# A change to a kernel

A Trainium2 kernel in raw Bass. Each change is traced through the code before it is run; then its result is given, and at the end why.

## The inputs

From the reference program:

~~~python
D_MODEL = 1024
BATCH = 1
SEQ = 256
DEPTH = 1
D_MIX = D_MODEL
N_MIXERS = 4
GROUP_W = D_MIX // N_MIXERS
HEAD_DIM = 64
N_HEADS_GROUP = GROUP_W // HEAD_DIM
QK_SCALE = HEAD_DIM ** -0.5
POOL_WINDOWS = (2, 4, 8, 16)
POOL_CH = GROUP_W // len(POOL_WINDOWS)
MAX_WINDOW = 16
RWKV_DECAY_LORA = 64
RWKV_A_LORA = 64
RWKV_GATE_LORA = 128
RWKV_COLS = 3 * GROUP_W + RWKV_DECAY_LORA + RWKV_A_LORA + RWKV_GATE_LORA
RWKV_GN_EPS = 64e-5
GLA_GATE_LORA = 16
GLA_GATE_TAU = 16.0
GLA_COLS = 4 * GROUP_W + GLA_GATE_LORA
CHUNK = 64
D_IN = GROUP_W + 4 * GROUP_W + RWKV_COLS + GLA_COLS
D_FF = 2816
NORM_EPS = 1e-6
GATE_FLOOR = 1e-30
DEPTH_2 = 2
GRID_W = 64
NA_HEADS = 16
NA_HEAD_DIM = D_MODEL // NA_HEADS
NA_WIN_H = 8
NA_WIN_W = 16
MLA_HEADS = 16
MLA_Q_LORA = D_MODEL // 4
MLA_KV_LORA = D_MODEL // 8
MLA_NOPE = 64
MLA_ROPE = 32
MLA_V = 64
ROPE_THETA = 10000.0
Q_BLOCK = 128
FFN_DIM = 2816
N_EXPERTS = 8
TOP_K = 2
EXPERT_DIM = 1792
_drawn_inputs = setup_inputs
def setup_inputs(seed=0):
    out = dict(first_inputs(seed))
    for name, value in second_inputs(seed + 1).items():
        if name != "x":
            out[name + "_2"] = value
    return out
def setup_inputs(seed=0):
    import zlib
    import numpy as np
    out = dict(_drawn_inputs(seed))
    spreads = {}
    factors = {'pool_b': 6.183,
     'rwkv_k_k': 3.78,
     'rwkv_ln_b': 8.0,
     'na_rpb_2': 4.934,
     'mla_q_norm_2': 8.0,
     'mla_kv_norm_2': 8.0,
     'final_norm_2': 5.563}
    for name, (base, spread) in spreads.items():
        noise = np.random.default_rng([zlib.crc32(name.encode()), seed]).standard_normal(out[name].shape)
        drawn = base * np.exp(spread * noise) if base else spread * noise
        out[name] = __import__('jax').numpy.asarray(drawn.astype(out[name].dtype))
    for name, factor in factors.items():
        out[name] = (out[name] * factor).astype(out[name].dtype)
    return out
~~~

## The kernel

This version passes the check below. Parts that the changes do not touch are left out, as marked.

~~~python
from contextlib import ExitStack
import numpy as np
import concourse.bass as bass
from concourse import mybir
F32 = mybir.dt.float32
F32R = mybir.dt.float32r
BF16 = mybir.dt.bfloat16
U32 = mybir.dt.uint32
ALU = mybir.AluOpType
ACT = mybir.ActivationFunctionType
AX_X = mybir.AxisListType.X
P = 128
T = 256
D = 1024
KT = D // P
NB = T // P
CW = 256
CHUNK = KT * CW
FFN_UNITS = 2816 // CW
EXPERTS = 8
EXPERT_UNITS = 1792 // CW
G = 256
GT = G // P
HD = 64
# ... lines 25 to 27 left out
MIX_TILES = 26
GLA_LORA = 16
ADA_W = 384
ADA_UNITS = 2 * 6 * D // ADA_W
MODS = 6 * KT
AH = 16
GRID = 64
ROWS = T // GRID
# ... lines 36 to 41 stand in the diff
    ("norm_ffn1", KT), ("norm_mix", KT), ("norm_ffn2", KT), ("norm_final", KT), ("pool_b", GT),
    ("pool_scale", GT), ("hgrn_lb_logits", GT), ("hgrn_norm", GT), ("rwkv_mu", 8), ("rwkv_w0", GT),
    ("rwkv_a0", GT), ("rwkv_k_k", GT), ("rwkv_k_a", GT), ("rwkv_r_k", GT), ("rwkv_ln_w", GT),
    ("rwkv_ln_b", GT), ("gla_b", GT), ("gla_norm", GT), ("c_2", KT), ("b_ada_2", 2 * MODS),
    ("mla_q_norm_2", GT), ("mla_kv_norm_2", 1), ("final_norm_2", KT),
]
NVEC = sum(n for _, n in VECTORS)
# ... lines 49 to 51 left out
def shape_constants():
# ... lines 53 to 70 left out
    first = np.clip(q - WIN_W // 2, 0, GRID - WIN_W)
# ... lines 72 to 80 left out
    turn = np.zeros((P, P))
    for i in range(ROPE // 2):
        a, b = HD + 2 * i, HD + 2 * i + 1
        turn[b, a], turn[a, b] = -1.0, 1.0
# ... lines 85 to 89 left out
    def pack(parts):
        at, where = 0, {}
# ... lines 92 to 96 left out
class Lane:
    def __init__(self, sem):
        self.sem, self.n, self.queue, self.seen = sem, 0, [], {}
    def mark(self):
        return (self.sem, self.n)
    def wait(self, *marks):
        for m in marks:
            if m is None:
                continue
            sem, value = m
            if value > 0 and self.seen.get(sem.name, 0) < value:
                self.seen[sem.name] = value
                self.queue.append(lambda e, s=sem, v=value: e.wait_ge(s, v))
    def step(self, make, *after):
        self.wait(*after)
        self.n += 1
        self.queue.append(lambda e: make(e).then_inc(self.sem, 1))
        return self.mark()
    def plain(self, make):
        self.queue.append(make)
    def loop(self, first, end, body):
        def run(e):
            with e.Fori(first, end) as i:
                body(e, i)
# ... lines 121 to 124 left out
def build_program(nc, a, out):
    (_, MAIN), (_, ATT) = shape_constants()
    stack = ExitStack()
    with stack:
        def sb(name, shape, dt=F32, ctx=stack):
            return ctx.enter_context(nc.sbuf_tensor("sb_" + name, shape, dt))
        def sem(name):
            return stack.enter_context(nc.semaphore(name))
        bank = [stack.enter_context(nc.psum_tensor(f"bank{i}", [P, 512], F32)) for i in range(8)]
        pe, act, dve, pool, sp = (Lane(sem("done_" + n)) for n in ("pe", "act", "dve", "pool", "sp"))
        raw = [sb(f"raw{s}", [P, CHUNK]) for s in range(3)]
        whi = [sb(f"whi{s}", [P, CHUNK], F32R) for s in range(3)]
        wlo = [sb(f"wlo{s}", [P, CHUNK], F32R) for s in range(3)]
        x = sb("x", [P, KT, T])
        xn = sb("xn", [P, KT, T])
        xhi = sb("xhi", [P, KT, T], F32R)
        xlo = sb("xlo", [P, KT, T], F32R)
# ... lines 142 to 144 left out
        sil = sb("sil", [P, 2, T])
        ada_raw = sb("ada_raw", [P, KT, ADA_W])
        ada_acc = sb("ada_acc", [P, ADA_W])
        cact = sb("cact", [P, KT])
        mod = sb("mod", [P, 2, MODS])
# ... lines 150 to 155 stand in the diff
            return cst[p0:p1, at:at + n]
        def V(name, i=0, p0=0, p1=P):
            return vec[p0:p1, VEC[name] + i:VEC[name] + i + 1]
        ident, ones = C("ident"), C("ones")
        def dma(lane, dst, src, name, *after):
            s = sem("in_" + name)
# ... lines 162 to 169 stand in the diff
        got_x = dma(act, x[:, :, :], a["x"], "x")
        got_vec = dma(act, vec[:, :], a["vec"], "vec")
        got_cst = dma(act, cst[:, :], a["cst"], "cst")
        for l in (pe, act, dve, pool):
            l.wait(got_vec, got_cst)
        m_zero = pool.step(lambda e: e.memset(zero[:, :], 0.0))
# ... lines 176 to 186 stand in the diff
            dve.plain(lambda e, s=s: e.sem_inc(s_lo[s], 1))
        def load(e, s, n, src):
            e.wait_ge(s_lo[s], n + 1)
            e.dma_start(raw[s][:, :], src).then_inc(s_raw[s], 16)
        def high(e, s, n):
            e.wait_ge(s_raw[s], 16 * n + 16)
            e.wait_ge(s_used[s], n + 1)
            e.activation(whi[s][:, :], raw[s][:, :], ACT.Copy).then_inc(s_hi[s], 1)
# ... lines 195 to 200 stand in the diff
            e.matmul(dst, wh, xl, start=False, stop=False, skip_group_check=skip)
            return e.matmul(dst, wl, xh, start=False, stop=last, skip_group_check=skip)
        def wtile(s, at):
# ... lines 204 to 234 stand in the diff
            for k in range(0, KT, 2):
                mh = act.step(lambda e, k=k: e.activation(xhi[:, k:k + 2, :], xn[:, k:k + 2, :], ACT.Copy),
                              *(m[k:k + 2] if isinstance(m, list) else (m,)))
                ml = dve.step(lambda e, k=k: e.tensor_tensor(xlo[:, k:k + 2, :], xn[:, k:k + 2, :],
                                                             xhi[:, k:k + 2, :], ALU.subtract), mh)
                parts += [ml, ml]
            return parts
        s_silu, s_mult, s_hhi, s_hlo = sem("silu_done"), sem("mult_done"), sem("h_high"), sem("h_low")
        s_ada_raw, s_ada, s_chain, s_adr = sem("ada_landed"), sem("ada_partial"), sem("ada_chain"), sem("ada_summed")
        s_ctmp = sem("h_before_weighting")
        for l, s in ((pe, s_adr), (dve, s_ada), (act, s_silu), (dve, s_mult), (dve, s_hlo)):
# ... lines 246 to 258 stand in the diff
                load(e, B_, b0[B_] + j, w[j, 1])
            def sp_ada(e, j):
                e.wait_ge(s_ada, ada_first + j + 1)
                e.dma_start(ada_raw[:, :, :], a["ada"][ada_first + j]).then_inc(s_ada_raw, 16)
            def sp_down(e, j):
                load(e, C_, b0[C_] + j, w[j, 2])
            def a_hhi(e, j):
                e.wait_ge(s_mult, u0 + j + 2)
                e.wait_ge(s_used[C_], b0[C_] + j + 1)
                e.activation(hhi[:, :, :], h[:, :, :], ACT.Copy).then_inc(s_hhi, 1)
            def a_silu(e, j):
                e.wait_ge(s_used[A_], b0[A_] + j + 2)
                e.wait_ge(s_mult, u0 + j + 1)
                e.activation(sil[:, :, :], GATE[:, :], ACT.Silu).then_inc(s_silu, 1)
            def v_hlo(e, j):
                e.wait_ge(s_hhi, u0 + j + 1)
                e.tensor_tensor(hlo[:, :, :], h[:, :, :], hhi[:, :, :], ALU.subtract).then_inc(s_hlo, 1)
            def v_mult(e, j):
                e.wait_ge(s_used[B_], b0[B_] + j + 2)
                e.wait_ge(s_hlo, u0 + j + 1)
                e.wait_ge(s_silu, u0 + j + 2)
                if weight is None:
                    e.tensor_tensor(h[:, :, :], sil[:, :, :], UP[:, :], ALU.mult).then_inc(s_mult, 1)
                else:
                    e.tensor_tensor(h[:, :, :], sil[:, :, :], UP[:, :], ALU.mult).then_inc(s_ctmp, 1)
                    e.wait_ge(s_ctmp, j + 1)
                    e.tensor_tensor(h[:, :, :], h[:, :, :], weight(j), ALU.mult).then_inc(s_mult, 1)
            def v_ada(e, j):
                e.wait_ge(s_ada_raw, 16 * (ada_first + j) + 16)
                e.wait_ge(s_adr, ada_first + j + 1)
                c0 = (ada_first + j) * (KT - 1)
                e.tensor_scalar(ada_acc[:, :], ada_raw[:, 0, :], cact[:, 0:1], None, ALU.mult).then_inc(s_chain, 1)
                for k in range(1, KT):
                    e.wait_ge(s_chain, c0 + k)
                    e.scalar_tensor_tensor(ada_acc[:, :], ada_raw[:, k, :], cact[:, k:k + 1], ada_acc[:, :],
                                           ALU.mult, ALU.add).then_inc(s_ada if k == KT - 1 else s_chain, 1)
            def p_ada(e, j):
                e.wait_ge(s_ada, ada_first + j + 2)
                for i in range(ADA_W // P):
                    l = e.matmul(MODP[:, bass.ds((ada_first + j) * (ADA_W // P) + i, 1)],
                                 ada_acc[:, i * P:(i + 1) * P], ones[:, 0:1], start=True, stop=True)
                l.then_inc(s_adr, 1)
            def p_gate(e, j, s, dst, free_sem, parts=None):
                e.wait_ge(s_lo[s], b0[s] + j + 2)
                e.wait_ge(free_sem, u0 + j + 1)
                for m in range(CW // P):
                    for k in range(KT):
                        if parts is not None and m == 0:
                            e.wait_ge(*parts[k])
                        l = product(e, dst[:, m * T:(m + 1) * T], wtile(s, k * CW + m * P),
                                    (xhi[:, k, :], xlo[:, k, :]), k == 0, k == KT - 1)
                l.then_inc(s_used[s], 1)
            def p_down(e, j):
                e.wait_ge(s_lo[C_], b0[C_] + j + 2)
# ... lines 313 to 318 left out
                l.then_inc(s_used[C_], 1)
# ... lines 320 to 324 left out
            def act_body(e, j, more=True):
                a_hhi(e, j - 1)
                high(e, C_, b0[C_] + j - 1)
                a_silu(e, j)
                if more:
                    high(e, A_, b0[A_] + j + 1)
                    high(e, B_, b0[B_] + j + 1)
# ... lines 332 to 351 stand in the diff
                sp.plain(lambda e: sp_ada(e, 0))
            sp.plain(lambda e: sp_down(e, 0))
            sp.loop(1, n - 1, sp_body)
# ... lines 355 to 427 stand in the diff
            for b in range(4):
                r += 2 * [dve.step(lambda e, b=b: e.scalar_tensor_tensor(
                    x[:, 2 * b:2 * b + 2, :], bank[b][:, :].rearrange("p (k t) -> p k t", k=2), 0.5,
                    x[:, 2 * b:2 * b + 2, :], ALU.mult, ALU.add), m)]
            return r
        def add_gated(gate, m):
            return [dve.step(lambda e, k=k: e.scalar_tensor_tensor(
                x[:, k, :], bank[k // 2][:, (k % 2) * T:(k % 2 + 1) * T], gate(k), x[:, k, :],
                ALU.mult, ALU.add), m) for k in range(KT)]
        def add_chunks(gate):
            def evac(c, b, m):
                r = None
                for i in range(2):
                    k = 2 * c + i
                    src = b[:, i * T:(i + 1) * T]
                    if gate is None:
                        r = dve.step(lambda e, k=k, src=src: e.tensor_tensor(x[:, k, :], src, x[:, k, :], ALU.add), m)
                    else:
                        r = dve.step(lambda e, k=k, src=src: e.scalar_tensor_tensor(
                            x[:, k, :], src, gate(k), x[:, k, :], ALU.mult, ALU.add), m)
# ... lines 448 to 460 stand in the diff
        mx = [dve.step(lambda e, k=k: e.scalar_tensor_tensor(x[:, k, :], x[:, k, :], V("norm_final", k),
                                                             rstd[:, 0, :], ALU.mult, ALU.mult), mm)
              for k in range(KT)]
        def take_mod(layer, pieces):
            b = VEC["b_ada_2"] + layer * MODS
            mt = dve.step(lambda e: e.tensor_tensor(mod[:, layer, :], MODP[:, layer * MODS:(layer + 1) * MODS],
                                                    vec[:, b:b + MODS], ALU.add), (s_adr, pieces + 1))
# ... lines 468 to 470 left out
            return mt
        def M(layer, part):
            return lambda k: mod[:, layer, part * KT + k:part * KT + k + 1]
        mt = take_mod(0, 2 * FFN_UNITS)
# ... lines 475 to 481 stand in the diff
        mx = latent(env, M(1, 2), m)
        m = norm(M(1, 4), M(1, 3), mx)
        with ExitStack() as ctx:
            comb, mc = router(env, ctx, m[-1])
# ... lines 486 to 492 stand in the diff
        stored = []
        for k in range(KT):
            m = dve.step(lambda e, k=k: e.scalar_tensor_tensor(xn[:, k, :], x[:, k, :], V("final_norm_2", k),
                                                               rstd[:, 0, :], ALU.mult, ALU.mult), mm)
            if k % 4 == 3:
                stored.append(dma(sp, out[:, k - 3:k + 1, :], xn[:, k - 3:k + 1, :], f"stored{k}", m))
        sp.wait(*stored)
        with nc.Block() as block:
            for lane, attach in ((sp, block.sync), (act, block.scalar), (dve, block.vector),
                                 (pe, block.tensor), (pool, block.gpsimd)):
                def run(e, lane=lane):
                    for item in lane.queue:
                        item(e)
                attach(run)
def token_mixer(env, m_in):
    a, sb, bank, pe, act, dve, pool = (env[n] for n in ("a", "sb", "bank", "pe", "act", "dve", "pool"))
# ... lines 509 to 515 stand in the diff
        g2 = sb("g2", [P, G], ctx=outer)
        gw2 = sb("gw2", [GLA_LORA, G], ctx=outer)
        wga = sb("wga", [P, KT, GLA_LORA], ctx=outer)
        ga = sb("ga", [GLA_LORA, T], ctx=outer)
# ... lines 520 to 531 stand in the diff
            src = b[:, :].rearrange("p (k t) -> p k t", k=2)
# ... lines 533 to 539 stand in the diff
        mga = act.step(lambda e: e.activation(ga[:, :], bank[3][0:GLA_LORA, 0:T], ACT.Copy), mga)
        meet()
        ready = list(em) + [mga]
        for l in (pe, act, dve, pool):
            l.wait(*ready, *w_lora, *w_pool)
        def TT(lane, o, i0, i1, op, *after):
            return lane.step(lambda e: e.tensor_tensor(o, i0, i1, op), *after)
        def TS(lane, o, i0, s1, s2, op0, op1, *after):
# ... lines 548 to 594 left out
        def gated_attention(q, k, g, vt, dst, *after):
            with ExitStack() as c2:
# ... lines 597 to 610 left out
                for n, w in enumerate(levels):
                    e_, pair = ex[n % 2], n % 2
                    if w:
# ... lines 614 to 622 left out
                        wait = (m4, m5)
                    else:
                        kk_, qq_, wait = kf, qf, tuple(after)
                    for hh in range(MH):
                        hp, ti = hh % 2 * HD, hh // 2 * T
                        bk = bank[2 * pair + hh % 2]
                        if w < P:
                            for blk in range(NB):
                                o = bk[:, (hh // 2) * T + blk * P:(hh // 2) * T + (blk + 1) * P]
                                mm = MM(o, kk_[hp:hp + HD, ti + blk * P:ti + (blk + 1) * P],
                                        qq_[hp:hp + HD, ti + blk * P:ti + (blk + 1) * P], True, True,
                                        *wait, m_cp[pair])
                        else:
                            o = bk[:, (hh // 2) * P:(hh // 2 + 1) * P]
                            mm = MM(o, kk_[hp:hp + HD, ti:ti + P], qq_[hp:hp + HD, ti + P:ti + 2 * P],
                                    True, True, *wait, m_cp[pair])
# ... lines 639 to 664 left out
        dve.wait(pool.step(lambda e: e.memset(unit[:, :], 1.0)))
        gate = sb("gate", [P, GT, T], ctx=outer)
# ... lines 667 to 677 left out
        m1 = dve.step(lambda e: e.reciprocal(lbs[:, 2:4], lbs[:, 0:2]), m0)
        m1 = TT(dve, lbs[:, 0:2], lbs[:, 0:2], lbs[:, 2:4], ALU.mult, m1)
        m1 = TT(dve, lbs[:, 4:6], lbs[:, 0:2], lbs[:, 0:2], ALU.subtract, m1)
# ... lines 681 to 687 left out
        m1 = TS(dve, gate[:, :, :], hf, 1e-30, None, ALU.max, None, mf)
# ... lines 689 to 693 left out
        mr = inv_root(rstd[:, 0, :], bank[6][:, 0:T], 1.0 / G, EPS, ms)
# ... lines 695 to 697 left out
        def head_rstd(dst, src, scale, eps, *after):
            m = AC(tmp[:, :, :], src, ACT.Square, *after)
            for i in range(GT):
                m2 = MM(bank[6][:, i * T:(i + 1) * T], C("headsum"), tmp[:, i, :], True, True, m)
            return inv_root(dst, bank[6][:, :].rearrange("p (k t) -> p k t", k=2), scale, eps, m2)
# ... lines 703 to 716 left out
        mr = head_rstd(rstd[:, :, :], gq, 1.0 / HD, EPS, mo)
# ... lines 718 to 721 left out
        with ExitStack() as c3:
# ... lines 723 to 726 left out
            qr = sb("qr", [P, GT, 2, T], ctx=c3)
# ... lines 728 to 745 left out
            for i in range(GT):
                mc = dve.step(lambda e, i=i: e.tensor_tensor_scan(cum[:, i, :], C("chunkkeep"), gate[:, i, :], 0.0,
# ... lines 748 to 797 left out
            mc_ = sb("mc", [P, NCH, HD], ctx=c3)
            qq = sb("qq", [P, T], ctx=c3)
            oo = sb("oo", [P, GT, T], ctx=c3)
# ... lines 801 to 805 left out
            for ti in range(GT):
# ... lines 807 to 809 left out
                for n, (hh, blk) in enumerate(probs):
                    if n == 2:
                        pe.wait(m[-1])
# ... lines 813 to 835 left out
                for w in (2, 4, 8, 16, 32):
                    if w == 2:
                        ml = TT(pool, akt[:, :, :], abt[:, :, :], bc4(C("level2")), ALU.mult, m_abt, mz)
                    for n in range(4):
                        mx = MM(bank[0][:, n * P:(n + 1) * P], akt[:, n, :], inv[:, n, :], True, True, ml, m_i, m_abt)
                    if w < 32:
                        ml = TT(pool, akt[:, :, :], abt[:, :, :], bc4(C(f"level{2 * w}")), ALU.mult, mx)
                    mx = AC(xx[:, :, :], b3(0), ACT.Copy, mx, m_it)
# ... lines 844 to 863 left out
                for c in (0, 2, 1):
                    if c == 1:
                        pe.wait(m2)
# ... lines 867 to 892 left out
                m1 = AC(oo[:, ti, :], bank[2][:, 0:T], ACT.Copy, mo_)
                m2 = TT(dve, oo[:, ti, RCHUNK:], bank[6][:, RCHUNK:T], oo[:, ti, RCHUNK:], ALU.add, m1, mm_)
                meet()
            for i in range(GT):
# ... lines 897 to 903 stand in the diff
                m_rwkv = TT(dve, r[:, i, :], oo[:, i, :], y[:, 4 + i, :], ALU.mult, m1)
            meet()
# ... lines 906 to 912 stand in the diff
    step, n = ap.ap[-1]
    return bass.AP(tensor=ap.tensor, offset=ap.offset + step * (n - 1), ap=[*ap.ap[:-1], [-step, n]])
def attend(env, ctx, tag, scores, values, scale, bias, m_ready, order=None):
    sb, bank, pe, act, dve, pool = (env[n] for n in ("sb", "bank", "pe", "act", "dve", "pool"))
    ident, y = env["ident"], env["xn"]
    s = [env["h"], env["sil"], sb(f"s2_{tag}", [P, NB, T], ctx=ctx)]
    pt = [env["rstd"], sb(f"pt_{tag}", [P, NB, T], ctx=ctx)]
    mx = sb(f"mx_{tag}", [P, AH, 4], ctx=ctx)
    m_exp, m_nrm, m_pv, m_tr, m_out = {}, {}, {}, {}, {}
    m_sread, m_tread = {}, {}
    def softmax(i):
# ... lines 924 to 936 left out
        m1 = dve.step(lambda e: e.tensor_scalar(mx[:, i, 0:2], mx[:, i, 0:2], -scale, None, ALU.mult), m1)
        m_sread[i] = m1
        for q in range(NB):
            m2 = act.step(lambda e, q=q: e.activation(sb_[:, q, :], src[:, q, :], ACT.Exp, bias=mx[:, i, q:q + 1],
                                                      scale=scale, accum_out=mx[:, i, 2 + q:3 + q]),
# ... lines 942 to 978 left out
def neighbourhood(env, gate, m_in):
    a, sb, bank, act, dve, pool = (env[n] for n in ("a", "sb", "bank", "act", "dve", "pool"))
    dma, meet, linear = (env[n] for n in ("dma", "meet", "linear"))
# ... lines 982 to 988 stand in the diff
        bias = sb("na_bias", [P, NB, AH, ROWS, GRID], ctx=ctx)
        win = sb("na_win", [P, GRID], ctx=ctx)
        rpb = a["rpb"]
        width = 2 * GRID - 1
        got = []
        for qr in range(ROWS):
# ... lines 995 to 1004 stand in the diff
                    bias[:, b, j], bias[:, b, j],
                    win[:, :].rearrange("p (r c) -> p r c", r=1).broadcast_to([P, ROWS, GRID]), ALU.add), *got)
        def evac_qk(c, b, m):
            dst = (q if c < 4 else k)[:, 2 * (c % 4):2 * (c % 4) + 2, :]
            src = b[:, :].rearrange("p (k t) -> p k t", k=2)
            if c < 4:
                dst, src = backwards(dst.rearrange("p k (r c) -> p (k r) c", c=GRID)), \
                    src.rearrange("p k (r c) -> p (k r) c", c=GRID)
            return dve.step(lambda e: e.tensor_scalar(dst, src, QK_SCALE if c < 4 else 1.0, None, ALU.mult), m)
# ... lines 1014 to 1030 stand in the diff
    a, sb, bank, pe, act, dve, pool = (env[n] for n in ("a", "sb", "bank", "pe", "act", "dve", "pool"))
    dma, meet, linear, V, y = (env[n] for n in ("dma", "meet", "linear", "V", "xn"))
# ... lines 1033 to 1054 stand in the diff
                for k_ in range(KT):
                    m = pe.step(lambda e, o=o, at=at, n=n, k_=k_: e.matmul(
                        o, wd[:, k_, at:at + n], y[:, k_, :], start=k_ == 0, stop=k_ == KT - 1), gd, m_in[-1])
            m1 = act.step(lambda e: e.activation(lat[:, 0:2, :], bank[0][:, :].rearrange("p (k t) -> p k t", k=2),
                                                 ACT.Copy), m)
            m2 = act.step(lambda e: e.activation(lat[:, 2, :], bank[1][:, 0:T], ACT.Copy), m)
            m3 = dve.step(lambda e: e.tensor_copy(kr[0:ROPE, :], bank[2][0:ROPE, 0:T]), m)
            meet()
        for l in (pe, dve, act, pool):
            l.wait(*got)
        ms = square_sum(lambda k_: lat[:, k_, :], 2, bank[3][:, 0:T], m1)
        mr = inv_root(rstd[:, 0, :], bank[3][:, 0:T], 1.0 / QL, EPS, ms)
# ... lines 1067 to 1070 left out
        mr = inv_root(rstd[:, 1, :], bank[3][:, T:2 * T], 1.0 / P, EPS, ms)
# ... lines 1072 to 1078 left out
        m1 = dve.step(lambda e: e.tensor_tensor(kr[rp, :], bank[2][rp, 0:T], A("cos", None, HD, QH), ALU.mult), m)
        m2 = dve.step(lambda e: e.tensor_tensor(k[rp, 0, :], bank[2][rp, T:2 * T], A("sin", None, HD, QH), ALU.mult), m)
        m1 = dve.step(lambda e: e.tensor_tensor(kr[rp, :], kr[rp, :], k[rp, 0, :], ALU.add), m1, m2)
# ... lines 1082 to 1097 left out
        for i in range(AH // 2):
# ... lines 1099 to 1116 left out
            two = lambda z: z.rearrange("p (n t) -> p n t", n=1).broadcast_to([ROPE, 2, T])
            m1 = pool.step(lambda e, qs=qs: e.tensor_tensor(qs[rp], qs[rp], two(A("cos", None, HD, QH)), ALU.mult), m)
            m2 = dve.step(lambda e, tb=tb, i=i: e.tensor_tensor(
                env["h"][rp, :, :], tb[rp, :].rearrange("p (h t) -> p h t", h=2), two(A("sin", None, HD, QH)),
                ALU.mult), m, mt_.get(i - 1))
            mt_[i] = dve.step(lambda e, qs=qs: e.tensor_tensor(qs[rp], qs[rp], env["h"][rp, :, :], ALU.add), m1, m2)
        meet()
# ... lines 1124 to 1144 stand in the diff
                                                     wr[:, k, :], start=k == 0, stop=k == KT - 1), got, m_in)
    m = dve.step(lambda e: e.tensor_copy(pr[:, :, :], bank[0][:, 0:NB * E].rearrange("p (b e) -> p b e", b=NB)), m)
    wide = lambda z: z.rearrange("p (b n) -> p b n", n=1).broadcast_to([P, NB, E])
    def TT(o, i0, i1, op, *after):
        return dve.step(lambda e: e.tensor_tensor(o, i0, i1, op), *after)
    m = dve.step(lambda e: e.reduce_max(st[:, :], pr[:, :, :], AX_X), m)
    m = TT(pr[:, :, :], pr[:, :, :], wide(st[:, :]), ALU.subtract, m)
# ... lines 1152 to 1160 left out
        m1 = TT(gt[:, b], other, own, ALU.is_gt, m)
        m2 = TT(eq[:, b], other, own, ALU.is_equal, m)
        m2 = TT(eq[:, b], eq[:, b], C("earlier").rearrange("p (e j) -> p e j", e=E), ALU.mult, m2)
# ... lines 1164 to 1168 left out
    for i in range(E):
# ... lines 1170 to 1174 left out
        if i % 2:
            mc = dve.step(lambda e, i=i, bk=bk: e.tensor_copy(
# ... lines 1177 to 1181 left out
def ffn_chunks(w_in, w_out):
    f = w_out.shape[0]
    down = w_out.reshape(f // CW, 2, P, D).transpose(0, 2, 1, 3).reshape(-1, P, CHUNK)
    return np.stack([column_chunks(w_in[:, :f]), column_chunks(w_in[:, f:]), down], axis=1)
def layout(inp):
    g = {k: np.asarray(v) for k, v in inp.items()}
    (main, _), (att, _) = shape_constants()
    tiles = lambda w: w.reshape(-1, P, w.shape[-1]).transpose(1, 0, 2)
    vec = np.concatenate([g[n].reshape(-1, P).T for n, _ in VECTORS], axis=1)
    w_in = g["w_in"][0]
# ... lines 1192 to 1201 left out
        "w_in": column_chunks(w_in[:, :MIX_TILES * P]), "w_in_ga": tiles(w_in[:, MIX_TILES * P:]),
# ... lines 1203 to 1208 left out
        "mla_down": tiles(g["mla_w_down_2"][0]), "mla_uq": tiles(g["mla_w_uq_2"][0]),
        "mla_ukv": g["mla_w_ukv_2"][0], "mla_o": column_chunks(g["mla_w_o_2"][0]),
        "router": tiles(g["moe_w_router_2"][0]),
    }
def kernel(**inputs):
# ... lines 1214 to 1222 left out
    got = r.results[0]["out"]
    return np.ascontiguousarray(got.transpose(2, 1, 0).reshape(1, T, D))
~~~

## The check

Each version is built for the chip and then run in the instruction-level simulator with its race detector on. The run must end, and the outputs must be finite and agree with the reference within bounds. A version can fail by a data race, a semaphore race, a deadlock, NaN or inf, wrong values, a read of memory that it has not written, or a refusal by the build. The simulator fills memory that was never written with NaN and refuses most reads of bytes that still belong to an earlier tile.

## Change 1, to the kernel above

~~~diff
--- before.py
+++ after.py
@@ -36,6 +36,7 @@
 WIN_H, WIN_W = 8, 16
 QL, ROPE, QH = 256, 32, 96
 EPS = 1e-6
+GN_EPS = 64e-5
 QK_SCALE = HD ** -0.5
 NEG = -1e30
 VECTORS = [
@@ -150,6 +151,8 @@
         cst = sb("cst", [P, sum(n for _, n in MAIN.values())])
         vec = sb("vec", [P, NVEC])
         rstd = sb("rstd", [P, 2, T])
+        epss = sb("epss", [P, 2])
+        sq = sb("sq", [P, 2, T])
         zero = sb("zero", [P, 512], BF16)
         def C(name, p0=0, p1=P):
             at, n = MAIN[name]
@@ -162,8 +165,10 @@
             lane.wait(*after)
             lane.queue.append(lambda e: e.dma_start(dst, src).then_inc(s, 16))
             return (s, 16)
+        scratch_free = [[]]
         def meet():
             marks = [l.mark() for l in (pe, act, dve, pool)]
+            scratch_free[0] = marks
             for l in (pe, act, dve, pool):
                 l.wait(*marks)
             return marks
@@ -176,11 +181,15 @@
         m_cact = act.step(lambda e: e.activation(cact[:, :], vec[:, VEC["c_2"]:VEC["c_2"] + KT], ACT.Silu), got_vec)
         dve.wait(m_cact)
         pe.wait(m_zero)
+        m_eps = pool.step(lambda e: e.memset(epss[:, 0:1], EPS))
+        act.wait(pool.step(lambda e: e.memset(epss[:, 1:2], GN_EPS)), m_eps)
         s_raw = [sem(f"raw_landed{s}") for s in range(3)]
         s_hi = [sem(f"high_ready{s}") for s in range(3)]
         s_lo = [sem(f"low_ready{s}") for s in range(3)]
         s_used = [sem(f"weights_used{s}") for s in range(3)]
         uses = [0, 0, 0]
+        turn = [0]
+        split_ahead = []
         for s in range(3):
             pe.plain(lambda e, s=s: e.sem_inc(s_used[s], 1))
             act.plain(lambda e, s=s: e.sem_inc(s_hi[s], 1))
@@ -195,6 +204,24 @@
         def low(e, s, n):
             e.wait_ge(s_hi[s], n + 2)
             e.tensor_tensor(wlo[s][:, :], raw[s][:, :], whi[s][:, :], ALU.subtract).then_inc(s_lo[s], 1)
+        def fetch(src):
+            if split_ahead and src is not None and split_ahead[0][2] is src:
+                s, nth, _ = split_ahead.pop(0)
+                return s, nth
+            assert not split_ahead
+            return fetch_now(src)
+        def fetch_now(src):
+            s = turn[0]
+            nth = uses[s]
+            turn[0] = (s + 1) % 3
+            uses[s] += 1
+            sp.plain(lambda e: load(e, s, nth, src))
+            act.plain(lambda e: high(e, s, nth))
+            dve.plain(lambda e: low(e, s, nth))
+            return s, nth
+        def ahead(*srcs):
+            for src in srcs:
+                split_ahead.append((*fetch_now(src), src))
         def product(e, dst, w, x_parts, first, last, skip=False):
             (wh, wl), (xh, xl) = w, x_parts
             e.matmul(dst, wh, xh, start=first, stop=False, skip_group_check=skip)
@@ -204,31 +231,38 @@
             return whi[s][:, at:at + P], wlo[s][:, at:at + P]
         def square_sum(src, tiles, dst, *after):
             marks = []
+            buf = lambda k: (sil if k % 4 < 2 else sq)[:, k % 2, :]
             for k in range(tiles):
                 mine = (after[k],) if len(after) == tiles else after
-                m = act.step(lambda e, k=k: e.activation(sil[:, k % 2, :], src(k), ACT.Square),
-                             *mine, marks[k - 2] if k >= 2 else None)
-                marks.append(pe.step(lambda e, k=k: e.matmul(dst, ones, sil[:, k % 2, :],
+                m = act.step(lambda e, k=k: e.activation(buf(k), src(k), ACT.Square),
+                             *mine, marks[k - 4] if k >= 4 else None)
+                marks.append(pe.step(lambda e, k=k: e.matmul(dst, ones, buf(k),
                                                              start=k == 0, stop=k == tiles - 1), m))
             return marks[-1]
         def inv_root(dst, src, scale, eps, *after):
-            m = dve.step(lambda e: e.tensor_scalar(dst, src, scale, eps, ALU.mult, ALU.add), *after)
-            m = act.step(lambda e: e.activation(dst, dst, ACT.Sqrt), m)
+            bias = epss[:, 0:1] if eps == EPS else epss[:, 1:2]
+            m = act.step(lambda e: e.activation(dst, src, ACT.Sqrt, bias=bias, scale=scale), *after)
             return dve.step(lambda e: e.reciprocal(dst, dst), m)
         def norm(gain, shift, after, *also):
             act.wait(*also)
             dve.wait(*also)
             m = square_sum(lambda k: x[:, k, :], KT, bank[6][:, 0:T], *after)
             m_r = inv_root(rstd[:, 0, :], bank[6][:, 0:T], 1.0 / D, EPS, m)
-            parts = []
+            parts, mh = [], []
+            def lows(k):
+                parts.append(dve.step(lambda e: e.tensor_tensor(
+                    xlo[:, k, :], xn[:, k, :], xhi[:, k, :], ALU.subtract), mh[k]))
             for k in range(KT):
                 m = dve.step(lambda e, k=k: e.scalar_tensor_tensor(
                     xn[:, k, :], x[:, k, :], gain(k), rstd[:, 0, :], ALU.mult, ALU.mult), m_r)
                 if shift is not None:
-                    m = dve.step(lambda e, k=k: e.tensor_scalar_add(xn[:, k, :], xn[:, k, :], shift(k)), m)
-                m = act.step(lambda e, k=k: e.activation(xhi[:, k, :], xn[:, k, :], ACT.Copy), m)
-                parts.append(dve.step(lambda e, k=k: e.tensor_tensor(
-                    xlo[:, k, :], xn[:, k, :], xhi[:, k, :], ALU.subtract), m))
+                    m = act.step(lambda e, k=k: e.activation(xn[:, k, :], xn[:, k, :], ACT.Identity,
+                                                             bias=shift(k)), m)
+                mh.append(act.step(lambda e, k=k: e.activation(xhi[:, k, :], xn[:, k, :], ACT.Copy), m))
+                if k >= 2:
+                    lows(k - 2)
+            lows(KT - 2)
+            lows(KT - 1)
             return parts
         def split_xn(m):
             parts = []
@@ -246,13 +280,16 @@
             l.plain(lambda e, s=s: e.sem_inc(s, 1))
         units_before = [0]
         GATE, UP, MODP = bank[4], bank[5], bank[7]
-        A_, B_, C_ = 0, 1, 2
-        def ffn(w, n, ada_first, ada_n, weight, parts, free, ada_after=None):
+        def ffn(w, n, ada_first, ada_n, weight, parts, free, following, ada_after=None):
             u0 = units_before[0]
             units_before[0] += n
-            b0 = list(uses)
+            (A_, na, _), (B_, nb, _) = split_ahead
+            split_ahead.clear()
+            C_ = turn[0]
+            b0 = {A_: na, B_: nb, C_: uses[C_]}
             for s in range(3):
-                uses[s] += n
+                uses[s] = b0[s] + n
+            turn[0] = A_
             has_ada = lambda j: ada_n > 0 and (not isinstance(j, int) or j < ada_n)
             def sp_in(e, j):
                 load(e, A_, b0[A_] + j, w[j, 0])
@@ -332,20 +369,19 @@
             def dve_body(e, j, more=True):
                 v_hlo(e, j - 1)
                 low(e, C_, b0[C_] + j - 1)
-                if has_ada(j):
-                    v_ada(e, j)
                 if more:
                     low(e, A_, b0[A_] + j + 1)
                 v_mult(e, j)
                 if more:
                     low(e, B_, b0[B_] + j + 1)
+                if has_ada(j):
+                    v_ada(e, j)
             def pe_body(e, j):
                 p_gate(e, j, A_, GATE, s_silu)
+                if has_ada(j - 1):
+                    p_ada(e, j - 1)
                 p_gate(e, j, B_, UP, s_mult)
                 p_down(e, j - 1)
-                if has_ada(j):
-                    p_ada(e, j)
-            sp.plain(lambda e: sp_in(e, 0))
             sp.plain(lambda e: sp_in(e, 1))
             sp.wait(ada_after)
             if has_ada(0):
@@ -355,73 +391,67 @@
             if has_ada(n - 1):
                 sp.plain(lambda e: sp_ada(e, n - 1))
             sp.plain(lambda e: sp_down(e, n - 1))
-            for j in (0, 1):
-                act.plain(lambda e, j=j: high(e, A_, b0[A_] + j))
-                act.plain(lambda e, j=j: high(e, B_, b0[B_] + j))
-                if j == 0:
-                    act.plain(lambda e: a_silu(e, 0))
+            act.plain(lambda e: a_silu(e, 0))
+            act.plain(lambda e: high(e, A_, b0[A_] + 1))
+            act.plain(lambda e: high(e, B_, b0[B_] + 1))
             act.loop(1, n - 1, act_body)
             act.plain(lambda e: act_body(e, n - 1, False))
             act.plain(lambda e: a_hhi(e, n - 1))
             act.plain(lambda e: high(e, C_, b0[C_] + n - 1))
-            dve.plain(lambda e: low(e, A_, b0[A_]))
-            dve.plain(lambda e: low(e, B_, b0[B_]))
-            if has_ada(0):
-                dve.plain(lambda e: v_ada(e, 0))
             dve.plain(lambda e: low(e, A_, b0[A_] + 1))
             dve.plain(lambda e: v_mult(e, 0))
             dve.plain(lambda e: low(e, B_, b0[B_] + 1))
+            if has_ada(0):
+                dve.plain(lambda e: v_ada(e, 0))
             dve.loop(1, n - 1, dve_body)
             dve.plain(lambda e: dve_body(e, n - 1, False))
             dve.plain(lambda e: v_hlo(e, n - 1))
             dve.plain(lambda e: low(e, C_, b0[C_] + n - 1))
+            ahead(*following)
             pe.wait(*free)
             for b in range(4):
                 pe.plain(lambda e, b=b: e.matmul(bank[b][:, :], zero[:, 0:P], zero[:, :], start=True, stop=False,
                                                  skip_group_check=True))
             pe.plain(lambda e: p_gate(e, 0, A_, GATE, s_silu, parts))
             pe.plain(lambda e: p_gate(e, 0, B_, UP, s_mult))
-            if has_ada(0):
-                pe.plain(lambda e: p_ada(e, 0))
             pe.loop(1, n - 1, pe_body)
             pe.plain(lambda e: pe_body(e, n - 1))
             pe.plain(lambda e: p_down(e, n - 1))
+            if has_ada(n - 1):
+                pe.plain(lambda e: p_ada(e, n - 1))
             for b in range(4):
                 m = pe.step(lambda e, b=b: e.matmul(bank[b][:, :], zero[:, 0:P], zero[:, :], start=False,
                                                     stop=True, skip_group_check=True))
             return m
-        def linear(w, n, evac, parts, form="channels"):
-            marks, done = [], []
-            for c in range(n):
-                s = c % 3
-                nth = uses[s]
-                uses[s] += 1
-                sp.plain(lambda e, s=s, nth=nth, c=c: load(e, s, nth, w[c]))
-                act.plain(lambda e, s=s, nth=nth: high(e, s, nth))
-                dve.plain(lambda e, s=s, nth=nth: low(e, s, nth))
-                dst = bank[4 + s]
+        def linear(chunks, evac, parts, following):
+            marks, done, slots = [], [], []
+            n = len(chunks)
+            def run(e, s, form, dst, first):
+                for m in range(2):
+                    for k in range(KT):
+                        if first and m == 0:
+                            e.wait_ge(*parts[k])
+                        if form == "channels":
+                            o = dst[:, m * T:(m + 1) * T]
+                            l = product(e, o, wtile(s, k * CW + m * P), (xhi[:, k, :], xlo[:, k, :]),
+                                        k == 0, k == KT - 1)
+                        else:
+                            o = dst[:, m * CW:(m + 1) * CW]
+                            wh, wl = (z[s][:, k * CW:(k + 1) * CW] for z in (whi, wlo))
+                            xh, xl = (z[:, k, m * P:(m + 1) * P] for z in (xhi, xlo))
+                            l = product(e, o, (xh, xl), (wh, wl), k == 0, k == KT - 1)
+                l.then_inc(s_used[s], 1)
+            for c, (src, form) in enumerate(chunks):
+                s, nth = fetch(src)
+                slots.append(s)
                 pe.wait((s_lo[s], nth + 2), marks[c - 3] if c >= 3 else None)
-                def run(e, s=s, dst=dst, c=c):
-                    for m in range(2):
-                        for k in range(KT):
-                            if c == 0 and m == 0:
-                                e.wait_ge(*parts[k])
-                            if form == "channels":
-                                o = dst[:, m * T:(m + 1) * T]
-                                l = product(e, o, wtile(s, k * CW + m * P), (xhi[:, k, :], xlo[:, k, :]),
-                                            k == 0, k == KT - 1)
-                            else:
-                                o = dst[:, m * CW:(m + 1) * CW]
-                                wh, wl = (z[s][:, k * CW:(k + 1) * CW] for z in (whi, wlo))
-                                xh, xl = (z[:, k, m * P:(m + 1) * P] for z in (xhi, xlo))
-                                l = product(e, o, (xh, xl), (wh, wl), k == 0, k == KT - 1)
-                    l.then_inc(s_used[s], 1)
-                pe.plain(run)
+                pe.plain(lambda e, s=s, form=form, c=c: run(e, s, form, bank[4 + s], c == 0))
                 done.append((s_used[s], nth + 2))
                 if c >= 2:
-                    marks.append(evac(c - 2, bank[4 + (c - 2) % 3], done[c - 2]))
+                    marks.append(evac(c - 2, bank[4 + slots[c - 2]], done[c - 2]))
+            ahead(*following)
             for c in range(max(n - 2, 0), n):
-                marks.append(evac(c, bank[4 + c % 3], done[c]))
+                marks.append(evac(c, bank[4 + slots[c]], done[c]))
             return marks
         def add_half(m):
             r = []
@@ -448,13 +478,18 @@
                 return r
             return evac
         env = dict(locals())
+        first = {n: (a[n][0, 0], a[n][0, 1]) for n in ("ffn1", "ffn2", "ffn3", "moe")}
+        chunks = {n: [a[n][c] for c in range(a[n].shape[0])]
+                  for n in ("w_in", "w_out", "na_qk", "na_v", "na_o", "mla_o")}
+        env |= {"first": first, "chunks": chunks}
+        ahead(*first["ffn1"])
         m = norm(lambda k: V("norm_ffn1", k), None, [got_x])
-        m = ffn(a["ffn1"], FFN_UNITS, 0, FFN_UNITS, None, m, [])
+        m = ffn(a["ffn1"], FFN_UNITS, 0, FFN_UNITS, None, m, [], chunks["w_in"][:2])
         mx = add_half(m)
         m = norm(lambda k: V("norm_mix", k), None, mx)
         mx = token_mixer(env, m)
         m = norm(lambda k: V("norm_ffn2", k), None, mx)
-        m = ffn(a["ffn2"], FFN_UNITS, FFN_UNITS, FFN_UNITS, None, m, [], mx[-1])
+        m = ffn(a["ffn2"], FFN_UNITS, FFN_UNITS, FFN_UNITS, None, m, [], chunks["na_qk"][:2], mx[-1])
         mx = add_half(m)
         mm = square_sum(lambda k: x[:, k, :], KT, bank[6][:, 0:T], *mx)
         mm = inv_root(rstd[:, 0, :], bank[6][:, 0:T], 1.0 / D, EPS, mm)
@@ -475,7 +510,7 @@
         m = norm(M(0, 1), M(0, 0), mx, mt)
         mx = neighbourhood(env, M(0, 2), m)
         m = norm(M(0, 4), M(0, 3), mx)
-        m = ffn(a["ffn3"], FFN_UNITS, 2 * FFN_UNITS, ADA_UNITS - 2 * FFN_UNITS, None, m, [])
+        m = ffn(a["ffn3"], FFN_UNITS, 2 * FFN_UNITS, ADA_UNITS - 2 * FFN_UNITS, None, m, [], chunks["mla_o"][:2])
         mx = add_gated(M(0, 5), m)
         mt = take_mod(1, ADA_UNITS)
         m = norm(M(1, 1), M(1, 0), mx, mt)
@@ -486,7 +521,7 @@
             m = ffn(a["moe"], EXPERTS * EXPERT_UNITS, 0, 0,
                     lambda j: comb[:, bass.ds(j // EXPERT_UNITS, 1), :].broadcast_to([P, 2, T])
                     if not isinstance(j, int) else
-                    comb[:, j // EXPERT_UNITS:j // EXPERT_UNITS + 1, :].broadcast_to([P, 2, T]), m, [mc])
+                    comb[:, j // EXPERT_UNITS:j // EXPERT_UNITS + 1, :].broadcast_to([P, 2, T]), m, [mc], [])
         mx = add_gated(M(1, 5), m)
         mm = square_sum(lambda k: x[:, k, :], KT, bank[6][:, 0:T], *mx)
         mm = inv_root(rstd[:, 0, :], bank[6][:, 0:T], 1.0 / D, EPS, mm)
@@ -509,7 +544,6 @@
     C, V, ident, ones, dma, meet = (env[n] for n in ("C", "V", "ident", "ones", "dma", "meet"))
     linear, square_sum, inv_root, rstd, y = (env[n] for n in ("linear", "square_sum", "inv_root", "rstd", "xn"))
     with ExitStack() as outer:
-        meet()
         p = sb("p", [P, MIX_TILES, T], ctx=outer)
         tok = sb("tok", [P, NB, T], ctx=outer)
         lora = sb("lora", [P, 2, G], ctx=outer)
@@ -520,12 +554,12 @@
         wp = sb("wp", [P, GT, P], ctx=outer)
         m_z = pool.step(lambda e: e.memset(lora[:, :, :], 0.0))
         m_zp = pool.step(lambda e: e.memset(wp[:, :, :], 0.0))
-        w_lora = [dma(act, lora[0:64, 0, :], a["rwkv_w2"], "rwkv_w2", m_z),
-                  dma(act, lora[64:128, 1, :], a["rwkv_a2"], "rwkv_a2", m_z),
-                  dma(act, g2[:, :], a["rwkv_g2"], "rwkv_g2"),
-                  dma(act, gw2[:, :], a["gla_w2"], "gla_w2"),
-                  dma(act, wga[:, :, :], a["w_in_ga"], "w_in_ga")]
-        w_pool = [dma(act, wp[i % 2 * 64:i % 2 * 64 + 64, i // 2, i % 2 * 64:i % 2 * 64 + 64],
+        w_lora = [dma(pool, lora[0:64, 0, :], a["rwkv_w2"], "rwkv_w2", m_z),
+                  dma(pool, lora[64:128, 1, :], a["rwkv_a2"], "rwkv_a2", m_z),
+                  dma(pool, g2[:, :], a["rwkv_g2"], "rwkv_g2"),
+                  dma(pool, gw2[:, :], a["gla_w2"], "gla_w2"),
+                  dma(pool, wga[:, :, :], a["w_in_ga"], "w_in_ga")]
+        w_pool = [dma(pool, wp[i % 2 * 64:i % 2 * 64 + 64, i // 2, i % 2 * 64:i % 2 * 64 + 64],
                       a["pool_w"][i], f"pool_w{i}", m_zp) for i in range(4)]
         def evac(c, b, m):
             dst = p[:, 2 * c:2 * c + 2, :]
@@ -533,7 +567,7 @@
             if c % 2:
                 return act.step(lambda e: e.activation(dst, src, ACT.Copy), m)
             return dve.step(lambda e: e.tensor_copy(dst, src), m)
-        em = linear(a["w_in"], MIX_TILES // 2, evac, m_in)
+        em = linear([(w, "channels") for w in env["chunks"]["w_in"]], evac, m_in, env["chunks"]["w_out"][:2])
         for k in range(KT):
             mga = pe.step(lambda e, k=k: e.matmul(bank[3][0:GLA_LORA, 0:T], wga[:, k, :], y[:, k, :],
                                                   start=k == 0, stop=k == KT - 1), w_lora[4], m_in[-1])
@@ -897,7 +931,7 @@
                 m1 = MM(bank[0][:, i * T:(i + 1) * T], C("headsum"), oo[:, i, :], True, True, m2)
             m1 = STT(oo[:, :, :], bank[0][:, :].rearrange("p (k t) -> p k t", k=2), -1.0 / HD, oo[:, :, :],
                      ALU.mult, ALU.add, m1)
-            mr = head_rstd(rstd[:, :, :], oo[:, :, :], 1.0 / HD, 64e-5, m1)
+            mr = head_rstd(rstd[:, :, :], oo[:, :, :], 1.0 / HD, GN_EPS, m1)
             for i in range(GT):
                 m1 = STT(oo[:, i, :], oo[:, i, :], V("rwkv_ln_w", i), rstd[:, i, :], ALU.mult, ALU.mult, mr)
                 m1 = STT(oo[:, i, :], oo[:, i, :], V("rwkv_ln_b", i), r[:, i, :], ALU.add, ALU.add, m1)
@@ -906,7 +940,7 @@
         for j, t0 in enumerate((0, 2, 10, 18)):
             m = dve.step(lambda e, j=j, t0=t0: e.tensor_copy(y[:, 2 * j:2 * j + 2, :], p[:, t0:t0 + 2, :]))
         m = env["split_xn"](m)
-        m = linear(a["w_out"], 4, env["add_chunks"](None), m)
+        m = linear([(w, "channels") for w in env["chunks"]["w_out"]], env["add_chunks"](None), m, env["first"]["ffn2"])
         meet()
     return [z for z in m for _ in range(2)]
 def backwards(ap):
@@ -982,7 +1016,7 @@
     assert ROWS <= WIN_H
     (_, _), (_, att) = shape_constants()
     with ExitStack() as ctx:
-        marks = meet()
+        marks = env["scratch_free"][0]
         q = sb("na_q", [P, 8, T], ctx=ctx)
         k = sb("na_k", [P, 8, T], ctx=ctx)
         v = sb("na_v", [P, NB, D], ctx=ctx)
@@ -995,10 +1029,10 @@
             for kr in range(ROWS):
                 src = bass.AP(tensor=rpb.tensor, offset=rpb.offset + (WIN_H - 1 + kr - qr) * width,
                               ap=[[1, GRID], [(2 * WIN_H - 1) * width, AH], [1, GRID]])
-                got.append(dma(act, bias[qr % 2 * GRID:(qr % 2 + 1) * GRID, qr // 2, :, kr, :], src,
+                got.append(dma(pool, bias[qr % 2 * GRID:(qr % 2 + 1) * GRID, qr // 2, :, kr, :], src,
                                f"bias{qr}{kr}", *marks))
         at = att["window"][0]
-        got.append(dma(act, win[:, :], a["att"][:, at:at + GRID], "window", *marks))
+        got.append(dma(pool, win[:, :], a["att"][:, at:at + GRID], "window", *marks))
         for b in range(NB):
             for j in range(AH):
                 m_b = pool.step(lambda e, b=b, j=j: e.tensor_tensor(
@@ -1014,17 +1048,18 @@
         def evac_v(c, b, m):
             dst = v[:, :, c * CW:(c + 1) * CW]
             return act.step(lambda e: e.activation(dst, b[:, :].rearrange("p (b n) -> p b n", b=NB), ACT.Copy), m)
-        m1 = linear(a["na_qk"], 8, evac_qk, m_in)
-        m2 = linear(a["na_v"], 4, evac_v, m_in, form="tokens")
+        ch = env["chunks"]
+        m1 = linear([(w, "channels") for w in ch["na_qk"]] + [(w, "tokens") for w in ch["na_v"]],
+                    lambda c, b, m: evac_qk(c, b, m) if c < 8 else evac_v(c - 8, b, m), m_in, ch["na_o"][:2])
         meet()
         def scores(i, qb):
             hp = i % 2 * HD
             return q[hp:hp + HD, i // 2, qb * P:(qb + 1) * P], k[hp:hp + HD, i // 2, :]
         m = attend(env, ctx, "na", scores, lambda i, kb: v[:, kb, i * HD:(i + 1) * HD], 1.0,
-                   bias[:, :, :, :, :].rearrange("p b h r c -> p b h (r c)"), [*m1, *m2, m_b],
+                   bias[:, :, :, :, :].rearrange("p b h r c -> p b h (r c)"), [*m1, m_b],
                    lambda z: backwards(z.rearrange("p (r c) -> p r c", c=GRID)))
         m = env["split_xn"](m)
-        m = linear(a["na_o"], 4, env["add_chunks"](gate), m)
+        m = linear([(w, "channels") for w in ch["na_o"]], env["add_chunks"](gate), m, env["first"]["ffn3"])
         meet()
     return [z for z in m for _ in range(2)]
 def latent(env, gate, m_in):
@@ -1033,22 +1068,22 @@
     square_sum, inv_root, rstd = (env[n] for n in ("square_sum", "inv_root", "rstd"))
     (_, _), (_, att) = shape_constants()
     with ExitStack() as ctx:
-        marks = meet()
+        marks = env["scratch_free"][0]
         tab = sb("tab", [P, sum(n for _, n in att.values())], ctx=ctx)
         wukv = sb("wukv", [P, AH * 2 * HD], ctx=ctx)
         v = sb("mla_v", [P, NB, D], ctx=ctx)
         lat = sb("lat", [P, 3, T], ctx=ctx)
         kr = sb("kr", [P, T], ctx=ctx)
         wuq = env["ada_raw"][:, :, :].rearrange("p k n -> p (k n)").rearrange("p (k n) -> p k n", k=2)
-        got = [dma(act, tab[:, :], a["att"], "tab", *marks), dma(act, wuq, a["mla_uq"], "uq", *marks),
-               dma(act, wukv[:, :], a["mla_ukv"], "ukv", *marks)]
         def A(name, n=None, p0=0, p1=P):
             at, w = att[name]
             return tab[p0:p1, at:at + (n or w)]
         rp = slice(HD, QH)
         with ExitStack() as c1:
             wd = sb("wd", [P, KT, QL + P + ROPE], ctx=c1)
-            gd = dma(act, wd[:, :, :], a["mla_down"], "down", *marks)
+            gd = dma(pool, wd[:, :, :], a["mla_down"], "down", *marks)
+            got = [dma(pool, tab[:, :], a["att"], "tab"), dma(pool, wukv[:, :], a["mla_ukv"], "ukv"),
+                   dma(pool, wuq, a["mla_uq"], "uq", (env["s_ada"], ADA_UNITS + 1))]
             outs = [(bank[0][:, 0:T], 0, P), (bank[0][:, T:2 * T], P, P), (bank[1][:, 0:T], 2 * P, P),
                     (bank[2][0:ROPE, 0:T], 3 * P, ROPE)]
             for o, at, n in outs:
@@ -1124,21 +1159,21 @@
         m = attend(env, ctx, "mla", lambda i, qb: (q[0:QH, i, qb * P:(qb + 1) * P], k[0:QH, i, :]),
                    lambda i, kb: v[:, kb, i * HD:(i + 1) * HD], float(QH) ** -0.5, None, [m_kr, m_v])
         m = env["split_xn"](m)
-        m = linear(a["mla_o"], 4, env["add_chunks"](gate), m)
+        m = linear([(w, "channels") for w in env["chunks"]["mla_o"]], env["add_chunks"](gate), m, env["first"]["moe"])
         meet()
     return [z for z in m for _ in range(2)]
 def router(env, ctx, m_in):
-    a, sb, bank, pe, act, dve = (env[n] for n in ("a", "sb", "bank", "pe", "act", "dve"))
+    a, sb, bank, pe, act, dve, pool = (env[n] for n in ("a", "sb", "bank", "pe", "act", "dve", "pool"))
     dma, meet, C, ident, xn = (env[n] for n in ("dma", "meet", "C", "ident", "xn"))
     E = EXPERTS
-    marks = meet()
+    marks = env["scratch_free"][0]
     comb = sb("comb", [P, E, T], ctx=ctx)
     wr = sb("wr", [P, KT, E], ctx=ctx)
     pr = sb("pr", [P, NB, E], ctx=ctx)
     st = sb("rst", [P, NB], ctx=ctx)
     gt = sb("rgt", [P, NB, E, E], ctx=ctx)
     eq = sb("req", [P, NB, E, E], ctx=ctx)
-    got = dma(act, wr[:, :, :], a["router"], "router", *marks)
+    got = dma(pool, wr[:, :, :], a["router"], "router", *marks)
     for b in range(NB):
         for k in range(KT):
             m = pe.step(lambda e, b=b, k=k: e.matmul(bank[0][:, b * E:(b + 1) * E], xn[:, k, b * P:(b + 1) * P],
~~~

### Trace

1. Hunks in order.
 - `GN_EPS`, `epss`, `sq` are new (SBUF grows by 2 KiB and 8 bytes per partition). `scratch_free` records each `meet()`. Pool memsets `epss`.
 - `turn`, `split_ahead`, `fetch`, `fetch_now` and `ahead` assign weight slots (raw/whi/wlo, s_raw/s_hi/s_lo/s_used).
 - `square_sum` rotates four buffers; `inv_root` becomes one ACT Sqrt; `norm` puts the shift on ACT and delays `lows`.
 - `ffn` takes slots from `split_ahead` and moves `v_ada` and `p_ada`. `linear` takes a chunk list and uses `bank[4 + s]`.
 - The call chain of `following` is new. The mixer, neighbourhood, latent and router lose their opening `meet()`, and their DMAs move to pool.

2. Constants. `act.wait(pool.step(... epss[:, 1:2] ...), m_eps)` precedes every `inv_root`, so both columns are written before ACT reads them. Bias is [P,1] and the destinations shown span all partitions. The printed calls pass only `EPS` or `GN_EPS`. Any other value would silently take column 1; lines 728 to 797 are left out, so that stays unseen.

3. Slot counts. Initial increments set s_lo, s_hi and s_used to 1. `ahead(*first["ffn1"])` gives slots 0 and 1 with nth 0; uses = [1,1,0] and turn = 2. `ffn` gets A_=0, B_=1, C_=2, b0 all 0, and sets uses to 11 each with turn 0. Then `w_in[:2]` take slots 0 and 1 at nth 11. `high` waits s_used ≥ 12, which is 1 plus eleven `p_gate` increments. `load` waits s_lo ≥ 12, the value after low 10. The counts agree.

4. Linear of 13 chunks: slots run 0,1,2,...,0 for c=12, then turn = 1. `w_out[:2]` take slots 1 and 2, whose previous users are chunks 10 and 11. Could queueing their `high` before evac 11 and 12 deadlock? PE chunk 10 waits marks[7], chunk 11 marks[8], both queued earlier, so no cycle. The four-chunk linear then starts at slot 1: slots 1,2,0,1, and `ffn2` gets slots 2 and 0 with C_=1. `b0` is a dictionary by slot, so the rotated assignment is consistent.

5. Identity in `fetch`: `split_ahead[0][2] is src` compares objects of the same `chunks` lists, sliced but not rebuilt. The chain is ffn1, w_in, w_out, ffn2, na_qk+na_v, na_o, ffn3, mla_o, moe, each with two entries ahead. The unpacking finds exactly two, and the assert sees an empty list.

6. Banks. With slot 1 first, does chunk 0 write `bank[5]`, or elsewhere bank 6, before an older reader ends? Its first matmul waits `parts[0]`. After `norm` that comes behind ACT's Sqrt read of bank 6 through `reciprocal`, xn, xhi and xlo. After `split_xn` it stands behind both the ACT and DVE work queued before it. Later reuse is three chunks apart with `marks[c - 3]`. For evacuation `bank[4 + slots[c]]` is the written bank. This closes.

7. `square_sum`: k=0,1 use sil; 2,3 sq; 4,5 sil after marks[0],[1]; 6,7 sq after marks[2],[3]. A following call is behind ACT's wait in `inv_root` on the last matmul. sil's last `v_mult` reader precedes `add_half` on DVE, which ACT awaits.

8. `inv_root` now lets ACT write rstd first. Does an older DVE reader race? In the final norms ACT waits the x marks made by DVE after those reads. In latent, ACT reads bank 3 columns 0:T and a later PE write uses T:2T in the same bank; that PE write waits an ACT Square queued after the Sqrt, assuming the order suggested by the printed `ms`, `mr` lines. ScalarE is strict FIFO according to the Trainium skill's page "TensorE: Matmul & The Clock Gate". The rstd reads at 695 to 716 are left out; the printed call waits `mo`, and nothing shown contradicts an order.

9. `norm`: does the same-engine Identity then Copy read stale xn? Copy has `m` from Identity as its wait, so completion is ordered. The DVE page warns against same-engine reads without a semaphore; here one exists. `shift(k)` reads mod; ACT waits `mt` through `*also`, and later norms inherit that. `lows` runs k=0..5 inside the loop, then 6 and 7: eight parts in index order.

10. Ada order. Body j has A gate, `p_ada(j-1)`, B gate. For j=1, `p_ada(0)` waits s_ada ≥ first+2, from `v_ada(0)` after `low(B,1)` on DVE. `v_ada(0)` needs s_adr ≥ first+1, already true. Does `low(B,1)` depend on gate B of unit 1? No, on unit 0. For j=5, `v_mult(5)` needs gate B(5), behind `p_ada(4)`, which needs `v_ada(4)` in the previous DVE body. No cycle. Last: ffn1 runs `p_ada(9)` then `p_ada(10)`. ffn3 has ten pieces: loop 0..8, `has_ada(9)` true, `has_ada(10)` false. Totals s_adr and s_ada are 1+11+11+10 = 33, matching `take_mod(1, 32)`. `take_mod(0,22)` gets 23. `sp_body` is left out; the printed SP ends wait only on earlier-unit products.

11. Removed meets. Before the mixer no scratch context is shown, so its memset has no earlier owner. Neighbourhood uses the mixer's final `meet` marks, latent the neighbourhood's, router the latent's; `scratch_free[0]` is read after each was set. Apart from `ada_raw`, and `h` and `sil`, which `attend` and `latent` borrow behind a later `meet()`, the intervening ffn calls use no printed scratch. Could latent's PE overwrite banks still read by `add_gated`? It waits `m_in[-1]`, a DVE mark after those reads. Router's bank 0 has the same wait.

12. Pool DMAs. lora and wp destinations wait m_z and m_zp. Bias and window DMAs are in `got` before the pool addition. In latent, tab and ukv follow gd on a lane that waited the marks. wuq overwrites ada_raw after `(env["s_ada"], ADA_UNITS + 1)` = 33, the last `v_ada` read. `s_ada` exists before `env = dict(locals())`. No transpose or cast is asked. Each bias DMA has 64·16 = 1024 short rows. The hang guide warns of too many descriptors on the Pool queue and gives the 16 KiB per partition carveout, but no count that these exceed.

13. Merged na linear: c<8 uses `evac_qk`, c=8..11 `evac_v(c - 8)`, so v columns 0..1023 are covered. Form and slot are bound by defaults. Marks include the v evacuations, replacing `m2`.

14. No certain fault emerges. The riskiest new access is the pool DMA of `uq` into `ada_raw`, closed by the s_ada wait at exactly 33. Remaining doubt lies in the left-out rstd readers, an unseen eps value and total space. The forecast is that the check passes.

Verdict before the run: it passes the check (chance of passing: 82 in 100).

### Result

The version passed the check.

## Why change 1 passed

A near version failed with a data race:

~~~text
RaceCondition: Single-core race (core 0)
WRITE(sb_ada_raw) without proper synchronization with prior op WRITE(sb_ada_raw) that updates ada_landed to 368, but this WRITE only waited on ada_landed >= 352. Both are SDMA packets (numbered per (queue, engine) ring, over the whole run, in the order their producers registered them): prior is packets on HWDGE queue of SP (qSPDynamicHW) engines 0,1,2,3,4,5,6,7,8,9,10,11,12,13,14,15 (#125 on engine 0); current is packets on SWDGE queue 0 (qPoolDynamic) engines 0,1,2,3,4,5,6,7,8,9,10,11,12,13,14,15 (#27 on engine 0): different DMA queues, and nothing but a waited semaphore orders packets across [cut]
[cut]
~~~

From that version to this one:

~~~diff
--- before.py
+++ after.py
@@ -1076,6 +1076,4 @@
         kr = sb("kr", [P, T], ctx=ctx)
         wuq = env["ada_raw"][:, :, :].rearrange("p k n -> p (k n)").rearrange("p (k n) -> p k n", k=2)
-        got = [dma(pool, tab[:, :], a["att"], "tab", *marks), dma(pool, wuq, a["mla_uq"], "uq", *marks),
-               dma(pool, wukv[:, :], a["mla_ukv"], "ukv", *marks)]
         def A(name, n=None, p0=0, p1=P):
             at, w = att[name]
@@ -1085,4 +1083,6 @@
             wd = sb("wd", [P, KT, QL + P + ROPE], ctx=c1)
             gd = dma(pool, wd[:, :, :], a["mla_down"], "down", *marks)
+            got = [dma(pool, tab[:, :], a["att"], "tab"), dma(pool, wukv[:, :], a["mla_ukv"], "ukv"),
+                   dma(pool, wuq, a["mla_uq"], "uq", (env["s_ada"], ADA_UNITS + 1))]
             outs = [(bank[0][:, 0:T], 0, P), (bank[0][:, T:2 * T], P, P), (bank[1][:, 0:T], 2 * P, P),
                     (bank[2][0:ROPE, 0:T], 3 * P, ROPE)]
~~~

The easiest place to break was `ada_raw`. `latent` reuses it as `wuq`, and the ffn3 call also fills it through `sp_ada`. Change 1 replaces `latent`'s opening `meet()` with `env["scratch_free"][0]`, the marks of the meet that ends `neighbourhood`. Those marks precede ffn3, so they cover none of its ten pieces.

The near version issued the `uq` DMA on pool with only `*marks`. Its message fits exactly: the prior write brings `ada_landed` to 368 = 16·22 + 16, piece 22, the first of ffn3. The `uq` write had only 352 = 16·22 behind it, the state after ffn2. In the kernel before the change, the opening `meet()` came after ffn3 and protected the buffer.

The passing version waits `(env["s_ada"], ADA_UNITS + 1)`. `ADA_UNITS` is 2·6·1024/384 = 32, and `s_ada` starts at 1, so 33 needs the final increment of all 32 `v_ada` calls. Each call waits for its landing and chains its reads through `s_chain`, so every earlier write and read of `ada_raw` is finished.

The deciding rule, that only a waited semaphore orders packets across DMA queues, is in the message; the Trainium skill's DMA page agrees. `tab` and `ukv` need no marks of their own, because pool has already waited them in the `meet()` that ends `neighbourhood`.

The trace in hindsight. The forecast was right. Step 12 decided it: it found that `uq` overwrites `ada_raw` and closed it with the wait at 33, and step 10 supplied the count 1+11+11+10 = 33. Step 11 rightly saw that the marks are older, with `ada_raw` left to step 12. 

Steps 8 and 14 rest partly on left-out `rstd` readers, step 2 on unseen `eps` values, and step 10 on the left-out `sp_body`. The pass settles that the total space fits, and for the simulator that those orders raise no race there. It does not settle the Pool-queue descriptor load of the bias DMAs on a chip, which was not run.

To carry over. When a fresh barrier is replaced by marks saved from an earlier one, check every buffer the old barrier guarded for uses made in between, above all a persistent buffer borrowed as scratch, and count the semaphore value that proves its last reader is done.
